# A change to a kernel

A Trainium2 kernel in Tile for eight cores. Each change is traced through the code before it is run; then its result is given, and at the end why.

## The inputs

From the reference program:

~~~python
D_MODEL = 2048
BATCH = 1
SEQ = 256
DEPTH = 2
HEAD_DIM = 128
N_HEADS = D_MODEL // HEAD_DIM
N_SB_HEADS = N_HEADS // 2
N_FOX_HEADS = N_HEADS - N_SB_HEADS
Q_BLOCK = 128
POOL_WINDOWS = (2, 4, 8, 16)
N_POOL_GROUPS = len(POOL_WINDOWS)
POOL_GROUP = D_MODEL // N_POOL_GROUPS
D_FF = ((int(8 * D_MODEL / 3) + 255) // 256) * 256
CONV_WIDTH = 3
N_MOD = 6
EPS = 1e-6
N_ATTN_LAYERS = (DEPTH + 1) // 2
N_POOL_LAYERS = DEPTH // 2
kernel_name = "stickbreak_fox_pool_convffn_adaln"
_drawn_inputs = setup_float32
def setup_float32(seed: int = 0) -> dict:
    key = jax.random.key(0)
    ks = jax.random.split(key, 16)
    n = jax.random.normal
    D, F2 = D_MODEL, 2 * D_FF
    return {
        "x": n(ks[0], (BATCH, SEQ, D), jnp.float32),
        "c": n(ks[1], (BATCH, D), jnp.float32),
        "w_mod": n(ks[2], (DEPTH, D, N_MOD * D), jnp.float32) * (0.5 * D ** -0.5),
        "b_mod": n(ks[3], (DEPTH, N_MOD * D), jnp.float32) * 0.02,
        "norm_gain": 1.0 + 0.1 * n(ks[4], (DEPTH, 2, D), jnp.float32),
        "w_attn_in": n(ks[5], (N_ATTN_LAYERS, D, 3 * D + N_FOX_HEADS), jnp.float32) * D ** -0.5,
        "b_forget": jax.random.uniform(ks[6], (N_ATTN_LAYERS, N_FOX_HEADS), jnp.float32, 1.0, 4.0),
        "w_attn_out": n(ks[7], (N_ATTN_LAYERS, D, D), jnp.float32) * D ** -0.5,
        "w_pool": n(ks[8], (N_POOL_LAYERS, N_POOL_GROUPS, POOL_GROUP, POOL_GROUP), jnp.float32) * POOL_GROUP ** -0.5,
        "pool_scale": 1.0 + 0.1 * n(ks[9], (N_POOL_LAYERS, D), jnp.float32),
        "w_up": n(ks[10], (DEPTH, D, F2), jnp.float32) * D ** -0.5,
        "conv_w": n(ks[11], (DEPTH, CONV_WIDTH, F2), jnp.float32) * CONV_WIDTH ** -0.5,
        "conv_b": n(ks[12], (DEPTH, F2), jnp.float32) * 0.02,
        "w_down": n(ks[13], (DEPTH, D_FF, D), jnp.float32) * D_FF ** -0.5,
        "final_gain": 1.0 + 0.1 * n(ks[14], (D,), jnp.float32),
    }
def setup_float32(seed=0):
    import zlib
    import numpy as np
    out = dict(_drawn_inputs(seed))
    spreads = {}
    factors = {'conv_b': 7.199}
    for name, (base, spread) in spreads.items():
        noise = np.random.default_rng([zlib.crc32(name.encode()), seed]).standard_normal(out[name].shape)
        drawn = base * np.exp(spread * noise) if base else spread * noise
        out[name] = __import__('jax').numpy.asarray(drawn.astype(out[name].dtype))
    for name, factor in factors.items():
        out[name] = (out[name] * factor).astype(out[name].dtype)
    return out
def setup_inputs():
    return {k: jnp.asarray(v).astype(jnp.bfloat16) for k, v in setup_float32(0).items()}
~~~

## The kernel

This version passes the check below.

~~~python
import ml_dtypes
import numpy as np
from concourse import bass, mybir
F32 = mybir.dt.float32
BF = mybir.dt.bfloat16
ACT = mybir.ActivationFunctionType
OP = mybir.AluOpType
AX = mybir.AxisListType
GROUPS = [list(range(8))]
D = 2048
KT = 16
FF = 5632
HID = 704
C0 = 384
C1 = HID - C0
EPS = 1e-6
NEG = -1e30
DEPTH_IN_FLIGHT = 3
WM = 6
UP_ORDER = (0, 1, 2, 5, 3, 4)
def input_shard_spec():
    eight = ("core_a", "core_b", "hbm")
    return {
        "x": (None, None, eight),
        "w_attn_out": (None, None, eight),
        "w_pool": (None, ("core_a", "core_b"), None, "hbm"),
        "w_down": (None, eight, None),
    }
def _tables():
    i = np.arange(128)
    bf = ml_dtypes.bfloat16
    common = np.zeros((128, 3, 128), np.float32)
    common[:, 0] = np.eye(128)
    common[:, 1] = np.where(i[:, None] >= i[None, :], NEG, 0.0)
    common[:, 2] = np.where(i[None, :] > i[:, None], NEG, 0.0)
    upper = np.where(i[:, None] >= i[None, :], -1.0, 0.0).astype(np.float32)
    band = np.zeros((8, 128, 3, 128), np.float32)
    per = np.zeros((8, 128, 8 + 256 + 128), np.float32)
    sel = np.zeros((8, 8, 256), np.float32)
    t = np.arange(256)
    for r in range(8):
        w = (2, 4, 8, 16)[r // 2]
        lag = i[None, :] - i[:, None]
        inside = ((lag >= 0) & (lag < w)).astype(np.float32)
        band[r, :, 0] = inside - np.diag(np.minimum(i + 1, w))
        band[r, :, 1] = inside - w * np.eye(128)
        band[r, :, 2] = ((lag + 128 >= 0) & (lag + 128 < w)).astype(np.float32)
        stick = 1.0 if r < 4 else 0.0
        per[r, :, 0] = 1.0 - stick
        per[r, :, 1] = 0.0 if r < 4 else NEG
        per[r, :, 2 + r // 2] = 1.0
        per[r, :, 8:264] = 1.0 / np.minimum(t + 1, w)
        per[r, :, 264:] = upper
        for h in range(2):
            sel[r, 2 * (r % 4) + h, h * 128 : h * 128 + 128] = 1.0
    return common.astype(bf), per, band.astype(bf), sel
def kernel(tc, ins, outs):
    nc = tc.nc
    out = outs[0]
    with (
        tc.sbuf_pool(name="cst", bufs=1) as cst,
        tc.sbuf_pool(name="wts", bufs=1) as wts,
        tc.sbuf_pool(name="tmp", bufs=2) as tmp,
        tc.psum_pool(name="psm", bufs=2) as psm,
        tc.manual_schedule(engines={mybir.EngineType.PE, mybir.EngineType.Activation, mybir.EngineType.DVE, mybir.EngineType.Pool}),
    ):
        common_np, fl_np, band_np, sel_np = _tables()
        t_common = nc.inline_tensor(common_np, "t_common")
        t_fl = nc.inline_tensor(fl_np, "t_fl")
        t_band = nc.inline_tensor(band_np, "t_band")
        t_sel = nc.inline_tensor(sel_np, "t_sel")
        nc.scalar.preload_act_table_set("natural_log_exp_and_others")
        pid = nc.sync.partition_id()
        pid_a = nc.scalar.partition_id()
        pid_g = nc.gpsimd.partition_id()
        pid_t = nc.tensor.partition_id()
        spare = ["ms"]
        def ps(tag, dt=F32, whole=False):
            tag = "ms" if whole and tag == "dn" else {"dn": "ms", "ms": spare[0]}.get(tag, tag)
            bufs = 4
            return psm.tile([128, 512 if dt == F32 else 1024], dt, tag=tag, bufs=bufs, name=f"ps_{tag}")
        bulk = []
        def load(dst, src, behind=None):
            ins_ = nc.sync.dma_start(out=dst, in_=src)
            if behind is not None:
                tc.add_manual_dep(
                    ins_.ins,
                    behind.ins.name,
                    mybir.DependencyInfo(mybir.DependencyClass.Sync, mybir.DependencyReason.SCHED_ONLY),
                    reason="let the exchange go first",
                )
            bulk.append(ins_)
            if len(bulk) > DEPTH_IN_FLIGHT:
                tc.add_manual_dep(
                    ins_.ins,
                    bulk[-1 - DEPTH_IN_FLIGHT].ins.name,
                    mybir.DependencyInfo(mybir.DependencyClass.Sync, mybir.DependencyReason.SCHED_ONLY),
                    reason="pace",
                )
            return ins_
        w_mod = [ins["w_mod"][l].rearrange("(k p) c -> p k c", p=128) for l in range(2)]
        def load_mod(l, j, behind=None):
            parts = []
            for q in range(2):
                w = wts.tile([128, 8, 256], BF, tag="wm", bufs=WM, name="wm")[:]
                load(w, w_mod[l][:, q * 8 : q * 8 + 8, bass.ds(pid * 256 + j * D, 256)], behind)
                parts.append(w)
            return parts
        x_tok = cst.tile([128, 2, 256], BF, name="x_tok")
        nc.scalar.dma_start(out=x_tok[:], in_=ins["x"][0].rearrange("(b p) c -> p b c", p=128))
        common = cst.tile([128, 3, 128], BF, name="common")
        nc.scalar.dma_start(out=common[:], in_=t_common[:])
        c_rows = cst.tile([16, 128], BF, name="c_rows")
        nc.scalar.dma_start(out=c_rows[:], in_=ins["c"][0, :].rearrange("(k p) -> k p", p=128))
        vec_rows = cst.tile([16, 256], BF, name="vec_rows")
        late_rows = cst.tile([2, 256], BF, name="late_rows")
        own_a = pid_a * 256
        nc.scalar.dma_start(
            out=vec_rows[0:12, :], in_=ins["b_mod"].rearrange("l (j c) -> (l j) c", c=D)[:, bass.ds(own_a, 256)]
        )
        nc.scalar.dma_start(
            out=vec_rows[12:16, :], in_=ins["norm_gain"].rearrange("l n c -> (l n) c")[:, bass.ds(own_a, 256)]
        )
        ident = common[:, 0, :]
        mask_s = common[:, 1, :]
        mask_f = common[:, 2, :]
        wm01 = load_mod(0, 1)
        wm00 = load_mod(0, 0)
        mean_w = cst.tile([128, 1], BF, name="mean_w")
        nc.vector.memset(mean_w[:], 1.0 / D)
        ones8 = cst.tile([8, 128], F32, name="ones8")
        nc.vector.memset(ones8[:], 1.0)
        neg_ones = cst.tile([128, 128], F32, name="neg_ones")
        nc.vector.memset(neg_ones[:], -1.0)
        eps_t = cst.tile([128, 1], F32, name="eps_t")
        nc.vector.memset(eps_t[:], EPS)
        one_t = cst.tile([128, 1], F32, name="one_t")
        nc.vector.memset(one_t[:], 1.0)
        class Block:
            def __init__(self, bufs, cut=1):
                n = len(bufs) * cut
                self.cm = tc.collective(replica_groups=GROUPS, shared_outs=[b[:] for b in bufs], sems=n)
                self.cc = self.cm.__enter__()
                size = 8 * 264 // cut
                self.bufs = bufs if cut == 1 else [b[:, i * size : i * size + size] for b in bufs for i in range(cut)]
                self.n = 0
            def send(self, dst, src, **pattern):
                recv = self.cc.sems[self.n]
                self.n += 1
                inc = self.cc.remote_dma_broadcast_einops(dst, src, remote_sem=recv, **pattern)
                self.cc.wait_inc(recv, inc, acquire=[dst])
                return dst
            def gather(self, src, width):
                flat = self.bufs[self.n][:, 0 : 8 * width]
                words = flat.bitcast(F32).rearrange("p (r f) -> p r f", r=8)
                self.send(words, src.bitcast(F32), repeat="R p f -> S p R f")
                return flat.rearrange("p (r f) -> p r f", r=8)
            def alltoall(self, src, width=256):
                g = self.bufs[self.n][:, 0 : 8 * width].rearrange("p (r f) -> p r f", r=8)
                return self.send(g, src, rearrange="R p S f -> S p R f")
            def close(self):
                assert self.n == len(self.bufs)
                self.cm.__exit__(None, None, None)
        def gx(n):
            return [tmp.tile([128, 8 * 264], BF, tag="gx", bufs=8, name=f"gx{i}") for i in range(n)]
        ss_all = cst.tile([128, 8, 2], F32, name="ss_all")
        blk = Block([ss_all, *gx(2)])
        ss = cst.tile([128, 2], F32, name="ss")
        for b in range(2):
            sq0 = tmp.tile([128, 256], F32, tag="ws", name="sq0", bufs=1)
            nc.scalar.activation(sq0[:], x_tok[:, b, :], ACT.Square, scale=float(D) ** -0.5, accum_out=ss[:, b : b + 1])
        blk.send(ss_all[:], ss[:], repeat="R p t -> S p R t")
        with tc.issue_after(blk.cc.last_trigger.ins):
            nc.gpsimd.dma_start(out=late_rows[0:1, :], in_=ins["pool_scale"][:, bass.ds(pid_g * 256, 256)])
            nc.gpsimd.dma_start(out=late_rows[1:2, :], in_=ins["pool_scale"][:, bass.ds(pid_g * 256, 256)])
            final_row = cst.tile([128, 256], BF, name="final_row")
            nc.gpsimd.dma_start(
                out=final_row[:],
                in_=ins["final_gain"][bass.ds(pid_g * 256, 256)].rearrange("(o c) -> o c", o=1).to_broadcast([128, 256]),
            )
            fl = cst.tile([128, 392], F32, name="fl")
            nc.gpsimd.dma_start(out=fl[:], in_=t_fl[bass.ds(pid_g, 1)].rearrange("a p f -> (a p) f"))
            sel = cst.tile([8, 256], F32, name="sel")
            nc.gpsimd.dma_start(out=sel[:], in_=t_sel[bass.ds(pid_g, 1)].rearrange("a p f -> (a p) f"))
            bfor = cst.tile([8, 1], BF, name="bfor")
            nc.gpsimd.dma_start(out=bfor[:], in_=ins["b_forget"][0, :].rearrange("(h o) -> h o", o=1))
            wf = cst.tile([128, KT, 8], BF, name="wf")
            nc.gpsimd.dma_start(
                out=wf[:], in_=ins["w_attn_in"][0][:, 3 * D : 3 * D + 8].rearrange("(k p) c -> p k c", p=128)
            )
            cv_rows = wts.tile([8, 2, HID], BF, tag="wmix", name="cv_rows")
            for src, row, n in ((ins["conv_w"].rearrange("l t c -> (l t) c"), 0, 6), (ins["conv_b"], 6, 2)):
                nc.gpsimd.dma_start(
                    out=cv_rows[row : row + n], in_=src.rearrange("a (s c) -> a s c", s=2)[:, :, bass.ds(pid_g * HID, HID)]
                )
            band = cst.tile([128, 3, 128], BF, name="band")
            nc.gpsimd.dma_start(out=band[:], in_=t_band[bass.ds(pid_g, 1)].rearrange("a p b f -> (a p) b f"))
            wd0 = wts.tile([128, 6 * D], BF, tag="wd0", bufs=1, name="wdn")
            nc.gpsimd.memset(wd0[64:128, 5 * D :], 0.0)
        not_stick = fl[:, 0:1]
        stick_bias = fl[:, 1:2]
        inv_count = fl[:, 8:264]
        upper = fl[:, 264:392]
        x = cst.tile([128, 2, 256], F32, name="x")
        px = ps("ms", BF)
        for b in range(2):
            for k in range(2):
                nc.tensor.transpose(
                    px[:, k * 256 + b * 128 : k * 256 + b * 128 + 128], x_tok[:, b, k * 128 : k * 128 + 128], ident
                )
        nc.vector.tensor_copy(x[:], px[:, 0:512].rearrange("p (k t) -> p k t", k=2))
        pv = ps("ms", BF)
        nc.tensor.transpose(pv[:, 36:52], c_rows[:], ident[0:16, 0:16])
        cvec = cst.tile([128, 16], F32, name="cvec")
        nc.vector.tensor_copy(cvec[:], pv[:, 36:52])
        cond = cst.tile([128, 16], BF, name="cond")
        ce = tmp.tile([128, 16], F32, name="ce", bufs=1)
        nc.scalar.activation(ce[:], cvec[:], ACT.Exp, scale=-1.0)
        nc.vector.tensor_scalar(ce[:], ce[:], 1.0, None, OP.add)
        nc.vector.reciprocal(ce[:], ce[:])
        nc.vector.tensor_tensor(cond[:], cvec[:], ce[:], OP.mult)
        def columns(rows, n, name):
            pv2 = ps("ms", BF)
            for k in range(2):
                nc.tensor.transpose(pv2[:, k * n : k * n + n], rows[:, k * 128 : k * 128 + 128], ident[0:n, 0:n])
            v = cst.tile([128, 2, n], F32, name=name)
            nc.vector.tensor_copy(v[:], pv2[:, 0 : 2 * n].rearrange("p (k v) -> p k v", k=2))
            return v
        def do_mod(l, j, parts):
            pm = ps("ms")
            for mt in range(2):
                for k in range(KT):
                    nc.tensor.matmul(
                        pm[:, mt : mt + 1],
                        parts[k // 8][:, k % 8, mt * 128 : mt * 128 + 128],
                        cond[:, k : k + 1],
                        start=(k == 0),
                        stop=(k == KT - 1),
                    )
            if not vec_box:
                vec_box.append(columns(vec_rows, 16, "vec"))
            vec = vec_box[0]
            res = cst.tile([128, 2], F32, name=f"mod{l}{j}")
            nc.vector.tensor_tensor(res[:], pm[:, 0:2], vec[:, :, l * 6 + j], OP.add)
            return res
        def mod(l, j):
            return do_mod(l, j, load_mod(l, j))
        def gain_of(l, n, sc):
            vec = vec_box[0]
            res = cst.tile([128, 2], F32, name=f"gain{l}{n}")
            nc.vector.scalar_tensor_tensor(res[:], sc[:], 1.0, vec[:, :, 12 + l * 2 + n], OP.add, OP.mult)
            return res
        def minus(v, name):
            res = cst.tile([128, 2], F32, name=name)
            nc.vector.tensor_scalar(res[:], v[:], -1.0, None, OP.mult)
            return res
        def half_of(t, hf):
            return t[:, :, hf * 128 : hf * 128 + 128]
        big = wts.tile([128, 6 * D], BF, tag="shared", bufs=1, name="wqkv")
        wqkv = big[:].rearrange("p (j k c) -> p j k c", j=3, k=KT)
        w_in = ins["w_attn_in"][0].rearrange("(k p) c -> p k c", p=128)
        def load_qkv(j, behind=None):
            for q in range(2):
                load(
                    wqkv[:, j, q * 8 : q * 8 + 8, :],
                    w_in[:, q * 8 : q * 8 + 8, bass.ds(pid * 256 + j * D, 256)],
                    behind,
                )
        load_qkv(0)
        vec_box = []
        gain = gain_of(0, 0, do_mod(0, 1, wm01))
        ssum = cst.tile([128, 2], F32, name="ssum0")
        nc.vector.tensor_reduce(ssum[:], ss_all[:].rearrange("p r t -> p t r"), axis=AX.X, op=OP.add)
        diag0 = tmp.tile([128, 2, 128], F32, tag="ws", name="diag0", bufs=1)
        for b in range(2):
            nc.vector.tensor_scalar(diag0[:, b, :], ident, ssum[:, b : b + 1], None, OP.mult)
        p2 = ps("ms")
        nc.tensor.matmul(p2[:, 0:256], neg_ones[:], diag0[:].rearrange("p b t -> p (b t)"), start=True, stop=True)
        rstd = cst.tile([128, 256], F32, name="rstd")
        nc.scalar.activation(rstd[:], p2[:, 0:256], ACT.Ln, bias=eps_t[:], scale=-1.0)
        nc.scalar.activation(rstd[:], rstd[:], ACT.Exp, scale=-0.5)
        sh = do_mod(0, 0, wm00)
        hh = {}
        for hf in range(2):
            tok = slice(hf * 128, hf * 128 + 128)
            xn = tmp.tile([128, 2, 128], F32, tag="part", name="xn")
            nc.vector.tensor_tensor(
                xn[:], half_of(x, hf), rstd[:, tok].unsqueeze(1).to_broadcast([128, 2, 128]), OP.mult
            )
            h = tmp.tile([128, 2, 128], BF, tag="sq", name="h")
            for k in range(2):
                last = nc.vector.tensor_scalar(
                    h[:, k, :], xn[:, k, :], gain[:, k : k + 1], sh[:, k : k + 1], OP.mult, OP.add
                )
            g = blk.gather(h[:].rearrange("p k t -> p (k t)"), 256)
            hh[hf] = g.rearrange("p r (k t) -> p (r k) t", k=2)
        blk.close()
        load_qkv(1, last)
        load_qkv(2)
        wm02 = load_mod(0, 2)
        wm04 = load_mod(0, 4)
        k_sb = cst.tile([128, 2, 256], BF, name="k_sb")
        v_sb = cst.tile([128, 2, 256], BF, name="v_sb")
        neg_f = cst.tile([8, 256], F32, name="neg_f")
        bfor32 = cst.tile([8, 1], F32, name="bfor32")
        nc.vector.tensor_copy(bfor32[:], bfor[:])
        ident32 = cst.tile([128, 128], F32, name="ident32")
        nc.vector.tensor_copy(ident32[:], ident)
        cv_mix = cst.tile([8, 128], BF, name="cv_mix")
        for s in range(2):
            nc.vector.tensor_copy(cv_mix[:, s * 64 : s * 64 + 64], cv_rows[:, s, 640:704])
        def softplus(dst, z, shape):
            a = tmp.tile(shape, F32, tag="spa", name=f"spa{shape[0]}", bufs=1)
            nc.scalar.activation(a[:], z, ACT.Abs)
            nc.scalar.activation(a[:], a[:], ACT.Exp, scale=-1.0)
            nc.scalar.activation(a[:], a[:], ACT.Ln, bias=one_t[0 : shape[0], :])
            nc.vector.scalar_tensor_tensor(dst, z, 0.0, a[:], OP.max, OP.add)
        blk = Block(gx(4))
        oo = {}
        def values(hf):
            h = hh[hf]
            pvv = ps("up")
            for k in range(KT):
                nc.tensor.matmul(
                    pvv[:, 0:256], h[:, k, :], wqkv[:, 2, k, :], start=(k == 0), stop=(k == KT - 1)
                )
            nc.vector.tensor_copy(v_sb[:, hf, :], pvv[:, 0:256])
        def attention(hf):
            h = hh[hf]
            nk = hf + 1
            n = 2 * nk * 128
            nkk = nk * 128
            q_sb = tmp.tile([128, 2, 128], BF, name="q_sb")
            def project(j):
                pq = ps("up")
                for hd in range(2):
                    for k in range(KT):
                        nc.tensor.matmul(
                            pq[:, hd * 128 : hd * 128 + 128],
                            wqkv[:, j, k, hd * 128 : hd * 128 + 128],
                            h[:, k, :],
                            start=(k == 0),
                            stop=(k == KT - 1),
                        )
                return pq[:, 0:256].rearrange("p (h t) -> p h t", h=2)
            nc.scalar.activation(q_sb[:], project(0), ACT.Copy, scale=128.0**-0.5)
            yield
            pf = ps("ms")
            for k in range(KT):
                nc.tensor.matmul(pf[0:8, 0:128], wf[:, k, :], h[:, k, :], start=(k == 0), stop=(k == KT - 1))
            zn = tmp.tile([8, 128], F32, tag="y0", name="zn")
            nc.vector.tensor_scalar(zn[:], pf[0:8, 0:128], bfor32[:], -1.0, OP.add, OP.mult)
            spf = tmp.tile([8, 128], F32, tag="y1", name="spf")
            softplus(spf[:], zn[:], [8, 128])
            nc.vector.tensor_tensor_scan(
                neg_f[:, hf * 128 : hf * 128 + 128],
                ones8[:],
                spf[:],
                0.0 if hf == 0 else neg_f[:, 127:128],
                OP.mult,
                OP.add,
            )
            yield
            nc.vector.tensor_copy(half_of(k_sb, hf), project(1))
            yield
            def scores(p, sp4):
                for hd in range(2):
                    for kb in range(nk):
                        dst = p[:, (hd * nk + kb) * 128 : (hd * nk + kb) * 128 + 128]
                        nc.tensor.matmul(
                            dst,
                            k_sb[:, hd, kb * 128 : kb * 128 + 128],
                            q_sb[:, hd, :],
                            start=True,
                            stop=(sp4 is None and kb < hf),
                        )
                        if kb == hf:
                            nc.tensor.matmul(dst, ident, mask_s, start=False, stop=(sp4 is None))
                        if sp4 is not None:
                            if kb + 1 < nk:
                                nc.tensor.matmul(dst, neg_ones[:], sp4[:, hd, kb + 1, :], start=False, stop=False)
                            nc.tensor.matmul(dst, upper[:], sp4[:, hd, kb, :], start=False, stop=True)
            zs = ps("ms")
            scores(zs, None)
            lg = ps("ms")
            for hd in range(2):
                dst = lg[:, hd * nkk : hd * nkk + nkk]
                nc.tensor.matmul(dst, q_sb[:, hd, :], k_sb[:, hd, 0:nkk], start=True, stop=False)
                nc.tensor.matmul(dst, sel[:, hd * 128 : hd * 128 + 128], neg_f[:, 0:nkk], start=False, stop=False)
                nc.tensor.matmul(dst[:, hf * 128 : hf * 128 + 128], ident, mask_f, start=False, stop=True)
            sp = tmp.tile([128, n], F32, tag="part", name=f"sp{hf}")
            softplus(sp[:], zs[:, 0:n], [128, n])
            mx = tmp.tile([128, 2], F32, name="mx")
            nc.vector.tensor_reduce(mx[:], lg[:, 0:n].rearrange("p (h k) -> p h k", h=2), axis=AX.X, op=OP.max)
            nc.vector.tensor_scalar(mx[:], mx[:], -1.0, None, OP.mult)
            pe = tmp.tile([128, n], F32, tag="part", name=f"pe{hf}")
            sm = tmp.tile([128, 2], F32, name="sm")
            for hd in range(2):
                nc.scalar.activation(
                    pe[:, hd * nkk : hd * nkk + nkk],
                    lg[:, hd * nkk : hd * nkk + nkk],
                    ACT.Exp,
                    bias=mx[:, hd : hd + 1],
                    accum_out=sm[:, hd : hd + 1],
                )
            nc.vector.reciprocal(sm[:], sm[:])
            nc.vector.tensor_scalar(sm[:], sm[:], not_stick, None, OP.mult)
            pn = tmp.tile([128, n], BF, tag="pn", name=f"pn{hf}", bufs=1)
            for hd in range(2):
                nc.vector.tensor_scalar(
                    pn[:, hd * nkk : hd * nkk + nkk], pe[:, hd * nkk : hd * nkk + nkk], sm[:, hd : hd + 1], None, OP.mult
                )
            yield
            zr = ps("ms")
            scores(zr, sp[:].rearrange("p (h b t) -> p h b t", h=2, b=nk))
            ws = tmp.tile([128, n], BF, tag="ws", name=f"ws{hf}", bufs=1)
            nc.scalar.activation(ws[:], zr[:, 0:n], ACT.Exp, bias=stick_bias)
            yield
            pt = ps("ms", BF)
            for i in range(2 * nk):
                nc.tensor.transpose(pt[:, i * 128 : i * 128 + 128], pn[:, i * 128 : i * 128 + 128], ident)
            wfx = tmp.tile([128, n], BF, tag="wfx", name=f"wfx{hf}", bufs=1)
            nc.vector.tensor_copy(wfx[:], pt[:, 0:n])
            yield
            po = ps("up")
            for hd in range(2):
                dst = po[:, hd * 128 : hd * 128 + 128]
                mm = [(w, kb) for w in (ws, wfx) for kb in range(nk)]
                for i, (w, kb) in enumerate(mm):
                    nc.tensor.matmul(
                        dst,
                        v_sb[:, kb, hd * 128 : hd * 128 + 128],
                        w[:, (hd * nk + kb) * 128 : (hd * nk + kb) * 128 + 128],
                        start=(i == 0),
                        stop=(i == len(mm) - 1),
                    )
            o = tmp.tile([128, 256], BF, tag="sq", name="o")
            nc.vector.tensor_copy(o[:], po[:, 0:256])
            oo[hf] = blk.gather(o[:], 256).rearrange("p r (k t) -> p (r k) t", k=2)
        def step(gen, n=1):
            for _ in range(n):
                next(gen, None)
        wm03 = load_mod(0, 3)
        wo = wts.tile([128, KT, 256], BF, tag="wo", name="wo")
        w_out = ins["w_attn_out"][0].rearrange("(k p) c -> p k c", p=128)
        for q in range(2):
            load(wo[:, q * 8 : q * 8 + 8, :], w_out[:, q * 8 : q * 8 + 8, :])
        def tap(l, t, mt):
            c = mt * 8 + (l * 3 + t if t < 3 else 6 + l)
            return cvv[:, c : c + 1]
        def residual(hf, p, g):
            for k in range(2):
                xv = x[:, k, hf * 128 : hf * 128 + 128]
                nc.vector.scalar_tensor_tensor(xv, p[:, k * 128 : k * 128 + 128], g[:, k : k + 1], xv, OP.mult, OP.add)
        def squares(hf, aside=False):
            sq = tmp.tile([128, 2, 128], BF, name="sq")
            if aside:
                nc.gpsimd.tensor_tensor(sq[:], half_of(x, hf), half_of(x, hf), OP.mult)
            else:
                nc.scalar.activation(sq[:], half_of(x, hf), ACT.Square)
            return sq
        def mean_square(sq):
            p1 = ps("ms")
            for k in range(2):
                nc.tensor.matmul(p1[:, 0:1], sq[:, k, :], mean_w[:], start=(k == 0), stop=(k == 1))
            return p1[:, 0:1]
        halo = {}
        sent = []
        def send_norm(hf, gain, width, front=None, aside=False):
            w = 2 * width + 2
            sq = squares(hf, aside)
            pay = tmp.tile([128, 264], BF, name="payload", bufs=3)
            for k in range(2):
                nc.vector.tensor_scalar(
                    pay[:, k * width + width - 128 : k * width + width],
                    x[:, k, hf * 128 : hf * 128 + 128],
                    gain[:, k : k + 1],
                    None,
                    OP.mult,
                )
            if front is not None:
                v = pay[:, 0:260].rearrange("p (k t) -> p k t", k=2)
                nc.vector.tensor_copy(v[:, :, 0:2], front)
                halo[hf] = v[:, :, 128:130]
            yield
            sent.append(nc.vector.tensor_copy(pay[:, 2 * width : w].bitcast(F32), mean_square(sq)))
            yield blk.gather(pay[:, 0:w], w), w
        def sum_squares(g, w, n=1):
            g32 = g.rearrange("p r f -> p (r f)").bitcast(F32).rearrange("p (r f) -> p r f", r=8)
            s = tmp.tile([128, 1], F32, name="ssum")
            nc.vector.tensor_reduce(s[:], g32[:, :, w // 2 - n : w // 2], axis=AX.XY, op=OP.add)
            return s
        rs = {}
        def send_ffn(hf, gain, nsh, aside=False):
            front = halo[0] if hf else nsh[:].unsqueeze(2).to_broadcast([128, 2, 2])
            yield from send_norm(hf, gain, 130, front, aside)
        def recv_ffn(l, hf, sent, dest, shared=(3, 6)):
            g, w = sent
            if hf == 0:
                rs[l] = tmp.tile([128, 258], F32, name="rs", bufs=1)
                nc.vector.memset(rs[l][:, 0:2], 1.0)
            s = sum_squares(g, w)
            diag = tmp.tile([128, 128], F32, name="diag", bufs=1)
            nc.vector.tensor_scalar(diag[:], ident, s[:], None, OP.mult)
            yield
            p = ps("ms")
            nc.tensor.matmul(p[:, 0:128], neg_ones[:], diag[:], start=True, stop=True)
            r = rs[l][:, 2 + hf * 128 : 130 + hf * 128]
            nc.scalar.activation(r, p[:, 0:128], ACT.Ln, bias=eps_t[:], scale=-1.0)
            nc.scalar.activation(r, r, ACT.Exp, scale=-0.5)
            lo = 2 if hf == 0 else 0
            scale = rs[l][:, hf * 128 + lo : hf * 128 + 130].unsqueeze(1).to_broadcast([128, 2, 130 - lo])
            for r in range(8):
                v = g[:, r, 0:260].rearrange("p (k t) -> p k t", k=2)[:, :, lo:130]
                (nc.gpsimd if r in shared else nc.vector).tensor_tensor(v, v, scale, OP.mult)
            dest[hf] = lambda k: g[:, k // 2, (k % 2) * 130 : (k % 2) * 130 + 130]
            yield
        def load_up(l, c, split=8, behind=None):
            w = ins["w_up"][l].rearrange("(k p) c -> p k c", p=128)
            lo, n = ((0, C0), (C0, C1))[c]
            ts = []
            for b in range(2):
                t = wts.tile([128, 16 * n], BF, tag=f"wup{c}", bufs=2, name="wup")
                t = t[:].rearrange("p (k s c) -> p k s c", k=8, s=2)
                ts.append(t)
            jobs = [(b, q, s) for b in range(2) for q in range(2) for s in range(2)]
            def run(some, behind):
                for b, q, s in some:
                    k = b * 8 + q * 4
                    load(
                        ts[b][:, q * 4 : q * 4 + 4, s, :],
                        w[:, k : k + 4, bass.ds(pid * HID + s * FF + lo, n)],
                        behind,
                    )
            run(jobs[:split], behind)
            return ts, lambda behind: run(jobs[split:], behind)
        def mix_up(chunks, other):
            mix = wts.tile([128, KT, 128], BF, tag="wmix", bufs=1, name="wmix")
            chunks.append(mix)
            for b in range(2):
                for s in range(2):
                    (other if b == 1 and s == 1 else nc.gpsimd).tensor_copy(
                        mix[:, b * 8 : b * 8 + 8, s * 64 : s * 64 + 64], chunks[1][b][:, :, s, 256:320]
                    )
                yield
        def load_down(l, t, groups=range(4), behind=None):
            v = t[:].rearrange("p (k c) -> p k c", k=6)
            src = ins["w_down"][l]
            for g in groups:
                c = slice(g * 512, g * 512 + 512)
                load(v[:, 0:5, c], src[0:640, c].rearrange("(k p) c -> p k c", p=128), behind)
                if g == 0:
                    load(v[0:64, 5, :], src[640:704, :])
            return v
        cbias = cst.tile([128, 2, 11], F32, name="cbias")
        def up_proj(hf, h, w, cv, act):
            def mm(dst, lhs, ks):
                for k in ks:
                    nc.tensor.matmul(dst, lhs(k), h(k), start=(k == 0), stop=(k == KT - 1))
            def cols(s, mt):
                c, lo = (0, mt * 128) if mt < 3 else (1, mt * 128 - C0)
                return lambda k: w[c][k // 8][:, k % 8, s, lo : lo + 128]
            class Conv:
                def __init__(self, lhs, mt, name):
                    self.lhs, self.mt, self.name = lhs, mt, name
                    self.p = None
                def start(self):
                    self.p = ps("up")
                    mm(self.p[:, 0:130], self.lhs, range(8))
                def newest(self):
                    if self.p is None:
                        self.start()
                    p = self.p
                    mm(p[:, 0:130], self.lhs, range(8, KT))
                    self.y = tmp.tile([128, 128], F32, name=self.name)
                    mt = self.mt
                    bias = cbias[:, cv, mt : mt + 1]
                    if hf == 0:
                        nc.vector.scalar_tensor_tensor(
                            bias, p[:, 0:1], nws[:, cv, mt : mt + 1], tap(cv, 3, mt), OP.mult, OP.add
                        )
                    nc.scalar.activation(self.y[:], p[:, 2:130], ACT.Identity, bias=bias, scale=tap(cv, 2, mt))
                def older(self, t):
                    y = self.y[:]
                    nc.vector.scalar_tensor_tensor(
                        y, self.p[:, t : t + 128], tap(cv, t, self.mt), y, OP.mult, OP.add
                    )
            class Unit:
                def __init__(self, mt):
                    self.mt, self.n = mt, 128
                    if mt == 5:
                        self.n = 64
                        self.convs = [Conv(lambda k: w[2][:, k, :], 10, "y0")]
                    else:
                        self.convs = [Conv(cols(1, mt), 5 + mt, "y1"), Conv(cols(0, mt), mt, "y0")]
                def split(self):
                    y = self.convs[0].y
                    if self.mt == 5:
                        yg = tmp.tile([64, 128], F32, name="yg64", bufs=1)
                        nc.vector.tensor_copy(yg[:], y[64:128, :])
                        y = yg
                    self.yg = y[:]
                def exp_ln(self):
                    self.e = tmp.tile([128, 128], F32, name="sig")[0 : self.n, :]
                    nc.scalar.activation(self.e, self.yg, ACT.Exp, scale=-1.0)
                    nc.scalar.activation(self.e, self.e, ACT.Ln, bias=one_t[0 : self.n, :])
                def sigmoid(self):
                    nc.scalar.activation(self.e, self.e, ACT.Exp, scale=-1.0)
                def times(self):
                    self.ya = self.convs[-1].y[0 : self.n, :]
                    nc.vector.tensor_tensor(self.ya, self.ya, self.yg, OP.mult)
                def store(self):
                    nc.vector.tensor_tensor(act[0 : self.n, self.mt, :], self.ya, self.e, OP.mult)
            order = UP_ORDER
            units = [Unit(mt) for mt in order]
            steps = [(u, s) for u in units for s in range(len(u.convs))]
            dve_fill = [[] for _ in range(len(steps) + 3)]
            act_fill = [[] for _ in range(len(steps) + 3)]
            first = 0
            for u in units[:-1]:
                j = first + len(u.convs) - 1
                act_fill[first + 1].append(u.exp_ln)
                act_fill[first + 2].append(u.sigmoid)
                dve_fill[j + 1].append(u.times)
                dve_fill[first + 3].append(u.store)
                first = j + 1
            final = units[-1]
            before = None
            mixing = mix_up(w, (nc.gpsimd, nc.vector)[cv]) if hf == 0 else None
            for i, (u, s) in enumerate(steps):
                if hf == 0 and i in ((0, 1), (2, 5))[cv]:
                    next(mixing)
                cv_now = u.convs[s]
                if hf == 0 and cv == 1 and i == 6:
                    for ua, sa in steps[6:9]:
                        ua.convs[sa].start()
                cv_now.newest()
                if u is final:
                    yield
                if before is not None:
                    ub, sb = before
                    ub.convs[sb].older(0)
                    if sb == 0:
                        ub.split()
                for f in dve_fill[i]:
                    f()
                cv_now.older(1)
                for f in act_fill[i]:
                    f()
                before = (u, s)
                if u is final and s == 0:
                    for f in dve_fill[i + 1]:
                        f()
                    dve_fill[i + 1] = []
                    cv_now.older(0)
                    u.split()
                    before = None
                if u is final and s == 1:
                    u.exp_ln()
                    u.sigmoid()
                    cv_now.older(0)
                    u.times()
                    u.store()
                yield
        evac = []
        def down_proj(hf, act, w, lead=6, cut=False):
            spare[0] = "up"
            part = tmp.tile([128, KT, 128], BF, tag="part", name="part")
            order = UP_ORDER
            sizes = (3, 3, 2, 3, 3, 2) if cut else (3, 3, 3, 3, 2, 2)
            groups = list(zip(("dn",) * 4 + ("up",) * 2, sizes))
            halves = []
            def mm(p, i, m, ks):
                if cut:
                    m = m % 8 * 2 + m // 8
                for k in ks:
                    nc.tensor.matmul(
                        p[:, i * 128 : i * 128 + 128],
                        w[:, k, m * 128 : m * 128 + 128],
                        act[:, k, :],
                        start=(k == order[0]),
                        stop=(k == order[-1]),
                    )
            opened = []
            m = 0
            for tag, n in groups:
                opened.append((ps(tag, whole=True), m, n))
                m += n
            for p, m, n in opened[:lead]:
                mm(p, 0, m, order[:-1])
            yield
            for g, (p, m, n) in enumerate(opened):
                mm(p, 0, m, order[-1:] if g < lead else order)
                for i in range(1, n):
                    mm(p, i, m + i, order)
                view = part[:, m : m + n, :].rearrange("p m t -> p (m t)")
                if g == 5:
                    evac.append(nc.scalar.copy(view, p[:, 0:256]))
                elif g % 2 == 0:
                    nc.scalar.copy(view, p[:, 0 : n * 128])
                else:
                    nc.vector.tensor_copy(view, p[:, 0 : n * 128])
                if cut and g in (2, 5):
                    halves.append(blk.alltoall(part[:, m + n - 8 : m + n, :], 128))
                if g < 5:
                    yield
            yield halves if cut else blk.alltoall(part[:].rearrange("p (s k) t -> p s (k t)", k=2))
        def reduce_own(rcv):
            p = ps("ms")
            for r in range(8):
                nc.tensor.matmul(p[:, 0:256], ident, rcv[:, r, :], start=(r == 0), stop=(r == 7))
            return p
        def weave(main, side):
            result = None
            for i, got in enumerate(main):
                result = got
                for gen in side.get(i, ()):
                    next(gen, None)
            return result
        def once(fn):
            fn()
            yield
        def up_act(hf, h, wup, cv, side):
            spare[0] = "ms"
            act = tmp.tile([128, 6, 128], BF, name="act")
            nc.gpsimd.memset(act[64:128, 5, :], 0.0)
            weave(up_proj(hf, h, wup, cv, act), side)
            return act
        def attn_out(hf):
            p = ps("dn")
            for mt in range(2):
                for k in range(KT):
                    nc.tensor.matmul(
                        p[:, mt * 128 : mt * 128 + 128],
                        wo[:, k, mt * 128 : mt * 128 + 128],
                        oo[hf][:, k, :],
                        start=(k == 0),
                        stop=(k == KT - 1),
                    )
            residual(hf, p, g1)
        wup0 = [load_up(0, 0)[0], load_up(0, 1)[0]]
        wdn0 = load_down(0, wd0)
        qa, qb = attention(0), attention(1)
        for gen in (qa, qb, qa, qa, qb, qa):
            step(gen)
        values(0)
        step(qa)
        step(qb)
        step(qa, 2)
        late = columns(late_rows, 2, "late")
        pc = ps("ms", BF)
        for mt in range(11):
            row = cv_rows[:, mt // 5, mt % 5 * 128 : mt % 5 * 128 + 128] if mt < 10 else cv_mix[:]
            nc.tensor.transpose(pc[:, mt * 8 : mt * 8 + 8], row, ident[0:8, 0:8])
        cvv = cst.tile([128, 88], F32, name="cvv")
        nc.vector.tensor_copy(cvv[:], pc[:, 0:88])
        cv3 = cvv[:].rearrange("p (m v) -> p m v", v=8)
        nws = cst.tile([128, 2, 11], F32, name="nws")
        for l in range(2):
            nc.vector.scalar_tensor_tensor(
                nws[:, l, :], cv3[:, :, l * 3], -1.0, cv3[:, :, l * 3 + 1], OP.mult, OP.subtract
            )
            nc.vector.tensor_tensor(nws[:, l, :], nws[:, l, :], cv3[:, :, l * 3 + 2], OP.subtract)
        step(qb)
        g1 = do_mod(0, 2, wm02)
        h0 = {}
        hh0, hh1 = {}, {}
        attn_out(0)
        gain2 = gain_of(0, 1, do_mod(0, 4, wm04))
        nsh2 = minus(do_mod(0, 3, wm03), "nsh2")
        f0a = send_ffn(0, gain2, nsh2)
        next(f0a)
        h0[0] = next(f0a)
        step(qb, 2)
        first = recv_ffn(0, 0, h0[0], hh0)
        step(first)
        values(1)
        step(qb)
        step(first)
        def second_half():
            attn_out(1)
            f0b = send_ffn(1, gain2, nsh2)
            next(f0b)
            yield
            h0[1] = next(f0b)
            blk.close()
            yield
            yield from recv_ffn(0, 1, h0[1], hh0, range(8))
        wm05 = load_mod(0, 5)
        wm11 = load_mod(1, 1)
        wm12 = load_mod(1, 2)
        wpc = wts.tile([128, 4, 256], BF, name="wpc")
        load(wpc[:], ins["w_pool"][0, 0].rearrange("(k p) c -> p k c", p=128))
        p_tok = cst.tile([128, 2, 256], BF, name="p_tok")
        h1 = {}
        rcv = {}
        mods = {}
        def between(hf):
            residual(hf, reduce_own(rcv[hf]), mods["g2"])
            parcel = send_norm(hf, mods["gainp"], 128, None, hf == 0)
            next(parcel)
            yield
            g, w = next(parcel)
            yield
            s = sum_squares(g, w)
            nc.scalar.activation(s[:], s[:], ACT.Ln, bias=eps_t[:])
            nc.scalar.activation(s[:], s[:], ACT.Exp, scale=-0.5)
            yield
            p = ps("ms")
            pair = pid_t & 6
            for k in range(4):
                nc.tensor.matmul(
                    p[:, 0:256],
                    g[:, bass.ds(pair + k // 2, 1), (k % 2) * 128 : (k % 2) * 128 + 128].rearrange("p o f -> p (o f)"),
                    wpc[:, k, :],
                    start=(k == 0),
                    stop=(k == 3),
                )
            nc.scalar.activation(p_tok[:, hf, :], p[:, 0:256], ACT.Copy, scale=s[:])
            yield
            pd = ps("ms")
            for k in range(2):
                dst = pd[:, k * 128 : k * 128 + 128]
                ch = slice(k * 128, k * 128 + 128)
                if hf == 1:
                    nc.tensor.matmul(dst, p_tok[:, 0, ch], band[:, 2, :], start=True, stop=False)
                nc.tensor.matmul(dst, p_tok[:, hf, ch], band[:, hf, :], start=(hf == 0), stop=True)
            d = tmp.tile([128, 256], F32, tag="ws", name="d", bufs=1)
            nc.vector.tensor_tensor(
                d[:].rearrange("p (k t) -> p k t", k=2),
                pd[:, 0:256].rearrange("p (k t) -> p k t", k=2),
                inv_count[:, hf * 128 : hf * 128 + 128].unsqueeze(1).to_broadcast([128, 2, 128]),
                OP.mult,
            )
            residual(hf, d, mods["gp"])
            parcel = send_ffn(hf, mods["gain3"], mods["nsh3"], True)
            next(parcel)
            yield
            h1[hf] = next(parcel)
            yield
        parts = {}
        def mod05():
            mods["g2"] = do_mod(0, 5, wm05)
            parts["14"] = load_mod(1, 4)
        def mod11():
            mods["gainp"] = gain_of(1, 0, do_mod(1, 1, wm11))
        def mod12():
            mods["gp"] = cst.tile([128, 2], F32, name="gp")
            nc.vector.tensor_tensor(mods["gp"][:], do_mod(1, 2, wm12)[:], late[:, :, 0], OP.mult)
        def mod14():
            mods["gain3"] = gain_of(1, 1, do_mod(1, 4, parts["14"]))
        def mod13():
            mods["nsh3"] = minus(do_mod(1, 3, parts["13"]), "nsh3")
        def mod15():
            g4 = do_mod(1, 5, parts["15"])
            mods["diag4"] = cst.tile([128, 2, 128], BF, name="diag4")
            for k in range(2):
                nc.vector.tensor_scalar(mods["diag4"][:, k, :], ident, g4[:, k : k + 1], None, OP.mult)
        wup1 = []
        rest_up = []
        def up1_first():
            ts, rest = load_up(1, 0, 6)
            wup1.append(ts)
            rest_up.append(rest)
        second = second_half()
        wd1 = wts.tile([128, 6 * D], BF, tag="shared", bufs=1, name="wdn")
        def clear():
            nc.gpsimd.memset(wd1[64:128, 5 * D :], 0.0)
        act = up_act(0, hh0[0], wup0, 0, {0: [once(clear)], 1: [second], 3: [second]})
        blk = Block(gx(6))
        rcv[0] = weave(down_proj(0, act, wdn0, 2), {1: [second], 2: [second, once(mod05)], 4: [once(mod11)]})
        parts["13"] = load_mod(1, 3, evac[-1])
        ga = between(0)
        act = up_act(
            1,
            hh0[1],
            wup0,
            0,
            {
                0: [once(mod12)],
                2: [ga],
                3: [once(mod14), ga, once(lambda: load_down(1, wd1, range(1), sent[-1]))],
                5: [once(mod13), once(up1_first), ga],
                6: [ga],
                7: [ga],
                9: [ga],
            },
        )
        rest_up[0](sent[-1])
        wup1.append(load_up(1, 1)[0])
        first = recv_ffn(1, 0, h1[0], hh1)
        rcv[1] = weave(down_proj(1, act, wdn0), {3: [first], 4: [first]})
        gb = between(1)
        def last_loads():
            parts["wdn1"] = load_down(1, wd1, range(1, 4), sent[-1])
            parts["15"] = load_mod(1, 5)
        blk_bufs = []
        def last_block():
            nonlocal blk
            blk.close()
            blk_bufs.extend(gx(4))
            blk = Block(blk_bufs, 2)
        act = up_act(0, hh1[0], wup1, 1, {2: [gb], 4: [gb, once(last_loads)], 6: [gb], 7: [gb], 8: [gb], 11: [gb]})
        wdn1 = parts["wdn1"]
        def finish(hf):
            both = blk_bufs[2 * hf + 1]
            banks = []
            for k in range(2):
                banks.append(ps("ms"))
                nc.tensor.matmul(
                    banks[k][:, 0:128], x[:, k, hf * 128 : hf * 128 + 128], ident32[:], start=True, stop=False
                )
            for k in range(2):
                for r in range(8):
                    nc.tensor.matmul(
                        banks[k][:, 0:128], rcv[hf][k][:, r, :], mods["diag4"][:, k, :], start=False, stop=(r == 7)
                    )
                pay = tmp.tile([128, 264], BF, name="payload", bufs=3)
                sq = tmp.tile([128, 128], F32, tag="sq", name="sqf")
                nc.scalar.activation(
                    sq[:],
                    banks[k][:, 0:128],
                    ACT.Square,
                    scale=float(D) ** -0.5,
                    accum_out=pay[:, 128:130].bitcast(F32),
                )
                ch = slice(k * 128, k * 128 + 128)
                nc.vector.tensor_tensor(pay[:, 0:128], banks[k][:, 0:128], final_row[:, ch], OP.mult)
                blk.gather(pay[:, 0:130], 130)
            yield
            s = tmp.tile([128, 1], F32, name="ssum")
            nc.vector.tensor_reduce(
                s[:].unsqueeze(2),
                both[:].bitcast(F32).rearrange("p (k w) -> p k w", k=2)[:, :, 0:520]
                .rearrange("p k (r f) -> p k r f", r=8)[:, :, :, 64],
                axis=AX.XY,
                op=OP.add,
            )
            g = both[:].rearrange("p (k w) -> p k w", k=2)[:, :, 0:1040].rearrange("p k (r f) -> p r k f", r=8)
            nc.scalar.activation(s[:], s[:], ACT.Ln, bias=eps_t[:])
            nc.scalar.activation(s[:], s[:], ACT.Exp, scale=-0.5)
            res = tmp.tile([128, 8, 256], BF, tag="part", name="res")
            def write(lo, hi, engine):
                rows = out[0, hf * 128 : hf * 128 + 128, lo * 256 : hi * 256]
                engine.dma_start(out=rows, in_=res[:, lo:hi, :].rearrange("p r f -> p (r f)"))
            split = res[:].rearrange("p r (k f) -> p r k f", k=2)
            nc.scalar.activation(split[:, 6:8], g[:, 6:8, :, 0:128], ACT.Copy, scale=s[:])
            write(6, 8, nc.scalar)
            for lo in (0, 2, 4):
                nc.vector.tensor_scalar(split[:, lo : lo + 2], g[:, lo : lo + 2, :, 0:128], s[:], None, OP.mult)
                write(lo, lo + 2, nc.sync)
            yield
        def second_recv():
            last_block()
            yield
            yield from recv_ffn(1, 1, h1[1], hh1)
        second = second_recv()
        rcv[0] = weave(down_proj(0, act, wdn1, cut=True), {0: [second], 3: [second], 4: [second]})
        fa = finish(0)
        act = up_act(1, hh1[1], wup1, 1, {3: [once(mod15)], 4: [fa]})
        rcv[1] = weave(down_proj(1, act, wdn1, cut=True), {0: [fa]})
        fb = finish(1)
        step(fb, 2)
        blk.close()
~~~

## The check

Each version is built for the chip and then run in the instruction-level simulator with its race detector on. The run must end, and the outputs must be finite and agree with the reference within bounds. A version can fail by a data race, a semaphore race, a deadlock, NaN or inf, wrong values, a read of memory that it has not written, or a refusal by the build. The simulator fills memory that was never written with NaN and refuses most reads of bytes that still belong to an earlier tile. Tile gives a tile its slot at its first write; tiles of one tag take their slots in the order in which the code first writes them, while other ready work may be reordered; a deadlock over slots is found when the kernel is built.

## Change 1, to the kernel above

~~~diff
--- before.py
+++ after.py
@@ -17,7 +17,7 @@
 NEG = -1e30
 DEPTH_IN_FLIGHT = 3
 WM = 6
-UP_ORDER = (0, 1, 2, 5, 3, 4)
+UP_ORDER = (0, 1, 2, 3, 5, 4)
 def input_shard_spec():
     eight = ("core_a", "core_b", "hbm")
     return {
~~~

### Trace

1. The diff has one hunk: `UP_ORDER` goes from (0, 1, 2, 5, 3, 4) to (0, 1, 2, 3, 5, 4). It is read as `order` in `up_proj` (units, `steps`, `dve_fill`, `act_fill`; tags "up", "y0", "y1", "sig", "yg64") and in `down_proj` (the k order of the accumulation over `act[:, k, :]`). No shape, semaphore or buffer count changes.

2. Steps by hand. Unit 5 has one conv, the others two, so there are 11 steps, i = 0..10.
Before: unit 0 at 0,1; 1 at 2,3; 2 at 4,5; 5 at 6; 3 at 7,8; 4 at 9,10.
After: 0 at 0,1; 1 at 2,3; 2 at 4,5; 3 at 6,7; 5 at 8; 4 at 9,10.

3. PSUM first. With cv == 1, `for ua, sa in steps[6:9]` starts three convs at i = 6. They are now unit 3's two and unit 5's one. Live "up" tiles are step 5's (its `older(0)` is still to come) plus three, which is four of `bufs = 4`. Step 9 takes step 5's slot, whose last reader ran at i = 6. The set is the same three convs in another order, so no slot waits on a later reader.

4. Does unit 5 find its weights? `w[2]` is appended and filled by `mix_up`, advanced at i = 0, 1 (cv 0) or 2, 5 (cv 1). Unit 5 now first reads at 8, or at 6 through `start()`, after both advances.

5. Rotation of "y0" (two slots): steps 1, 3, 5, 7, 8, 10. Step 8 reuses step 5's slot; unit 2 stores at `dve_fill[7]`. Step 10 reuses step 7's slot, so it is enough that unit 3 has stored by i = 9. The fill lists must be walked to know.

6. Fill lists. The code puts `exp_ln` at first+1, `sigmoid` at first+2, `times` at j+1, and `dve_fill[first + 3].append(u.store)`.
Unit 0 (first 0): store at 3. Unit 1 (first 2): store at 5. Unit 2 (first 4): store at 7.
Unit 3 (first 6, j 7): exp_ln 7, sigmoid 8, times 8, store 9. This closes step 5's rotation question, since list 9 runs at i = 9 before step 10.
Unit 5 (first 8, j 8): exp_ln 9, sigmoid 10, times 9, store 11.

7. Who runs `dve_fill[11]`? The lists have length `len(steps) + 3` = 14, so the append is legal. The loop `for i, (u, s) in enumerate(steps)` ends at i = 10 and runs `for f in dve_fill[i]`. The one look ahead is under `if u is final and s == 0`, at i = 9, and runs `dve_fill[10]`, which is now empty. At i = 10 with s == 1 only the final unit's own `exp_ln`, `sigmoid`, `older(0)`, `times`, `store` are called. Nothing follows the loop. List 11 is never run.
In the old order the largest entry was unit 3's store at first+3 = 10, which the look ahead ran; unit 5's store was at 9. So nothing was lost there.

8. Consequence: `act[0 : self.n, self.mt, :]` with n = 64, mt = 5 is never written. Does another line write act[0:64, 5, :]? `up_act` has only `nc.gpsimd.memset(act[64:128, 5, :], 0.0)`, the other half. The remaining stores write mt 0 to 4. No line closes it.

9. The reader: `down_proj` calls `mm(p, 0, m, order[:-1])`, and k = 5 is in it, with moving operand `act[:, k, :]` over all 128 partitions. On the first `up_act` the "act" slot is fresh, so partitions 0 to 63 of column block 5 hold bytes never written, which the simulator fills with NaN. The matching rows `w[0:64, 5, :]` are real weights, and even a zero weight would not remove a NaN. The third and fourth `up_act` reuse the two "act" slots, and there the same bytes would belong to an earlier tile.

10. `down_proj` otherwise: order[0] = 0 and order[-1] = 4 as before, so start and stop still fall on the first and last k. The number of yields in `up_proj` is unchanged, so the `side` schedules keep their places.

11. Weighing: slots, weights and accumulation flags close. The lost store of unit 5 is certain on every schedule. It is met at the first `down_proj`, as a matmul read of half a column block that no instruction wrote. The forecast is a read of never-written memory, with NaN (E) as the near alternative naming.

Verdict before the run: it reads memory that it has not written, or goes out of bounds (chance of passing: 2 in 100).

### Result

The version read memory that it had not written, or went out of bounds.

~~~text
concourse.bass_interp.WorkerFailure: Worker process crashed during simulation: 1 (exit code 1), 2 (exit code 1), 3 (exit code 1), 4 (exit code 1), 5 (exit code 1), 6 (exit code 1), 7 (exit code 1), 8 (exit code 1)
Worker 1 raised RuntimeError: Attempt to read data for sbuf tensor act_919 (id: 120) accessed memory that's partially uninitialized
(The other workers' errors are in this exception's `raised`, and on stderr.)
~~~

## Trying a fix

Steps 6 to 8 of the trace found this fault: unit 5's `store` lands in `dve_fill[11]`, which nothing runs, so `act[0:64, 5, :]` stays unwritten. The message's `act_919`, "partially uninitialized", names that tile. A repair can run list 11 after unit 5's `sigmoid` in `act_fill[10]`; moving the store to list 10 would place it before.

~~~diff
--- before.py
+++ after.py
@@ -657,4 +657,6 @@
                     before = None
                 if u is final and s == 1:
+                    for f in dve_fill[i + 1]:
+                        f()
                     u.exp_ln()
                     u.sigmoid()
~~~

At i = 10 the patched block runs list 11 directly after `act_fill[10]`, so the store reads a finished sigmoid and `down_proj` finds all of `act`. Unit 5 holds its "y0" and "sig" tiles until then, beside only unit 4's: two of two slots, with unit 3 already stored at i = 9. No yield moves and no list runs twice. The remaining risk is a second fault in the reordered use of PSUM or weights, which the counts do not show. Chance of passing: 93 in 100.

The patched version passed the check.

The run confirms that one drain of list 11, after unit 5's sigmoid, is enough in the simulator; the patched version was not run on a chip. It cures the fault, keeps the new order whole and gives up nothing of it. The forecast's "beside only unit 4's" is false for "sig": unit 4's tile is first written after the drained store. An order that ends in 5 would still skip the `s == 1` block.

## Why change 1 failed

The rule comes from the code: a fill list runs only if the loop, which ends at i = 10, or its look-ahead reaches it. The check's rule on unwritten memory then refuses the read; that the refused read is the first `down_proj` is likely. Before the change unit 5 stood at step 6, with its store in list 9, and that placement protected these lines. A chip would be harmed, though not run: leftover bytes would be multiplied by the real rows `src[640:704, :]` of `w_down`, and unit 5's 64 channels would be lost.

The trace in hindsight. The forecast was right. Steps 6 and 7 decided it, step 8 ruled out another writer and step 9 found the reader. Recounted: 11 steps, unit 3 at 6 and 7, unit 5 at 8, 14 lists, "y0" at 1, 3, 5, 7, 8, 10, four live "up" tiles at i = 6. Step 9's remark on the third and fourth `up_act` was not run, since the simulation stopped, likely at the first `down_proj`. That remark is also doubtful: every `up_act` loses the same store, so the earlier `act` tiles never wrote those bytes either. The patched version passed with the new order in place, so the check met no second fault behind the first, and the slot and weight counts of steps 3 to 5 agree with that run.

To carry over. When a change reorders units of unequal length in a software pipeline whose deferred work is filed by index, recompute each unit's slot and check that it falls within the indices that the loop, or its final look-ahead, drains.
